# A change to a kernel

A Trainium2 kernel in raw Bass. Each change is traced through the code before it is run; then its result is given, and at the end why.

## The inputs

From the reference program:

~~~python
D_MODEL = 1024
BATCH = 1
SEQ = 1024
DEPTH = 1
DEC_BATCH = 8
DEC_SEQ = 8
PAST_LEN = 1024
PAGE_SIZE = 128
HG_HEADS = 4
HG_DK = 128
HG_DV = 128
HG_KW = HG_HEADS * HG_DK
HG_WIDTH = HG_HEADS * HG_DV
HG_CHUNK = 32
FOX_HEADS = 8
FOX_DH = 64
FOX_WIDTH = FOX_HEADS * FOX_DH
Q_BLOCK = 128
D_FF = 4 * D_MODEL
N_BRANCH = 2
N_MOD = 6
RMS_EPS = 1e-6
SPLIT_SIZES = (HG_KW, HG_KW, HG_WIDTH, HG_WIDTH, FOX_WIDTH, FOX_WIDTH, FOX_WIDTH, FOX_HEADS, N_BRANCH * D_MODEL)
IN_COLS = sum(SPLIT_SIZES)
SPLIT_IDX = [int(i) for i in np.cumsum(SPLIT_SIZES)[:-1]]
kernel_name = "hybrid_hgrn2_fox_adaln_step"
_drawn_inputs = setup_inputs
def setup_inputs(seed: int = 0) -> dict:
    key = jax.random.key(seed)
    ks = jax.random.split(key, 32)
    f32 = jnp.float32
    def nrm(k, shape, scale):
        return jax.random.normal(k, shape, f32) * scale
    n_pages = PAST_LEN // PAGE_SIZE
    n_used = DEC_BATCH * n_pages
    n_phys = n_used + max(1, n_used // 4)
    page_table = jax.random.permutation(ks[0], n_phys)[:n_used].reshape(DEC_BATCH, n_pages).astype(jnp.int32)
    return {
        'x_prompt': nrm(ks[1], (BATCH, SEQ, D_MODEL), 1.0),
        'x_sample': nrm(ks[2], (DEC_BATCH, DEC_SEQ, D_MODEL), 1.0),
        'c_prompt': nrm(ks[3], (BATCH, D_MODEL), 1.0),
        'c_sample': nrm(ks[4], (DEC_BATCH, D_MODEL), 1.0),
        'cache_k': nrm(ks[5], (DEPTH, n_phys, PAGE_SIZE, FOX_HEADS, FOX_DH), 1.0),
        'cache_v': nrm(ks[6], (DEPTH, n_phys, PAGE_SIZE, FOX_HEADS, FOX_DH), 1.0),
        'cache_logf': jax.nn.log_sigmoid(2.0 + nrm(ks[7], (DEPTH, n_phys, PAGE_SIZE, FOX_HEADS), 1.0)),
        'state_hgrn': nrm(ks[8], (DEPTH, DEC_BATCH, HG_HEADS, HG_DK, HG_DV), 0.5),
        'page_table': page_table,
        'ada_w': nrm(ks[9], (DEPTH, D_MODEL, N_MOD * D_MODEL), 0.5 * D_MODEL ** -0.5),
        'ada_b': nrm(ks[10], (DEPTH, N_MOD * D_MODEL), 0.02),
        'norm_mix_pre': 1.0 + nrm(ks[11], (DEPTH, D_MODEL), 0.02),
        'norm_mix_post': 1.0 + nrm(ks[12], (DEPTH, D_MODEL), 0.02),
        'norm_mlp_pre': 1.0 + nrm(ks[13], (DEPTH, D_MODEL), 0.02),
        'norm_mlp_post': 1.0 + nrm(ks[14], (DEPTH, D_MODEL), 0.02),
        'w_in': nrm(ks[15], (DEPTH, D_MODEL, IN_COLS), D_MODEL ** -0.5),
        'hgrn_lower_bounds': nrm(ks[16], (DEPTH + 1, HG_KW), 0.1),
        'hgrn_onorm': 1.0 + nrm(ks[17], (DEPTH, HG_DV), 0.02),
        'fox_b_f': 2.0 + nrm(ks[18], (DEPTH, FOX_HEADS), 0.1),
        'w_br_h': nrm(ks[19], (DEPTH, HG_WIDTH, D_MODEL), HG_WIDTH ** -0.5),
        'w_br_f': nrm(ks[20], (DEPTH, FOX_WIDTH, D_MODEL), FOX_WIDTH ** -0.5),
        'w_out': nrm(ks[21], (DEPTH, D_MODEL, D_MODEL), D_MODEL ** -0.5),
        'w_mlp_up': nrm(ks[22], (DEPTH, D_MODEL, D_FF), D_MODEL ** -0.5),
        'w_mlp_down': nrm(ks[23], (DEPTH, D_FF, D_MODEL), D_FF ** -0.5),
    }
def setup_inputs(seed=0):
    import zlib
    import numpy as np
    out = dict(_drawn_inputs(seed))
    spreads = {}
    factors = {'norm_mix_pre': 2.936,
     'norm_mix_post': 62.491,
     'norm_mlp_pre': 80.337,
     'norm_mlp_post': 113.319,
     'hgrn_onorm': 23.368,
     'cache_v': 2.953,
     'cache_logf': 64.0,
     'cache_k': 3.017}
    for name, (base, spread) in spreads.items():
        noise = np.random.default_rng([zlib.crc32(name.encode()), seed]).standard_normal(out[name].shape)
        drawn = base * np.exp(spread * noise) if base else spread * noise
        out[name] = __import__('jax').numpy.asarray(drawn.astype(out[name].dtype))
    for name, factor in factors.items():
        out[name] = (out[name] * factor).astype(out[name].dtype)
    return out
~~~

## The kernel

This version passes the check below. Parts that the changes do not touch are left out, as marked.

~~~python
from contextlib import ExitStack
import concourse.bass as bass
from concourse import mybir
F32 = mybir.dt.float32
F32R = mybir.dt.float32r
BF16 = mybir.dt.bfloat16
I32 = mybir.dt.int32
ALU = mybir.AluOpType
ACT = mybir.ActivationFunctionType
AX = mybir.AxisListType.X
P = 128
NEG = -1e30
EPS = 1e-6
HG_CHUNK = 32
def build_layer(nc, x_prompt, x_sample, c_prompt, c_sample, cache_k, cache_v, cache_logf, state_hgrn, page_table,
# ... lines 16 to 30 left out
    FF = w_mlp_up.shape[2]
# ... lines 32 to 37 left out
    H = T // 4
    HS = TS // 4
    NHB = FF // (8 * P)
# ... lines 41 to 62 left out
    yp_v = y_prompt[0].rearrange("(t p) n -> p t n", p=P)
    ys_v = y_sample.rearrange("b l n -> (b l) n")
# ... lines 65 to 71 left out
    with ExitStack() as ctx:
# ... lines 73 to 76 left out
        def laid_over(name, at, n, dt=F32):
# ... lines 78 to 128 left out
        def cut_r(at, n, rows=P):
# ... lines 130 to 189 left out
        y_ready, y_sq, y_rstd, x1_ready, x1_sq, x1_rstd, rows_calc, rows_tr, rows_stored, rows_landed = map(
            sem, ("y_ready", "y_sq", "y_rstd", "x1_ready", "x1_sq", "x1_rstd", "rows_calc", "rows_tr", "rows_stored",
                  "rows_landed"))
# ... lines 193 to 195 left out
        fin_scaled, fin_stored, fin_sample, fin_eps, merged_split = map(
            sem, ("fin_scaled", "fin_stored", "fin_sample", "fin_eps", "merged_split"))
        mw_landed = [sem(f"mw_landed{i}") for i in range(2)]
        mw_summed, mw_hi, mw_lo, prod_done, act_cp, fin_first, dve_read, y_added = map(
            sem, ("mw_summed", "mw_hi", "mw_lo", "prod_done", "act_cp", "fin_first", "dve_read", "y_added"))
# ... lines 201 to 206 left out
        def phase_end(eng, me, k, wait=True):
# ... lines 208 to 344 left out
        def tokens_of(v, s):
# ... lines 346 to 350 left out
            return v.rearrange(spread, c=H)[..., H - HS:H]
# ... lines 352 to 366 left out
        yT = words(29800, 4, 4, H)
# ... lines 368 to 371 left out
        C12, C11, C22, C21 = range(4)
        CELL = {(0, 0): C11, (0, 1): C12, (1, 0): C21, (1, 1): C22}
        U_AT = [36456 + 14 * H * k for k in range(4)]
# ... lines 375 to 378 left out
        NQ = 16 * NHB
        NF = 5
        def job_list():
            yield "U", 0, 0, 0
            for g in range(2):
                for b in range(NHB):
                    for p in range(1, 4):
                        yield "U", g, b, p
                    if b < NHB - 1:
                        yield "U", g, b + 1, 0
                    elif g == 0:
                        yield "U", 1, 0, 0
                    for p in range(4):
                        yield "D", g, b, p
        JOBS = list(job_list())
        assert len(JOBS) == NQ
        def up_count(g, b, p):
            return 16 * g + 4 * b + p
        STEPS = [4 if kind == "U" else 7 for kind, g, b, p in JOBS]
        FIRST = [sum(STEPS[0:q]) for q in range(NQ + 1)]
        PRODUCTS = [(q, i) for q in range(NQ) for i in range(STEPS[q])]
        DOWN_NO = [sum(kind == "D" for kind, g, b, p in JOBS[0:q]) for q in range(NQ + 1)]
        EVICTED = [(q, i) for q in range(NQ) for i in range(4 if JOBS[q][0] == "U" else 7)]
        FIRST_BANK = FIRST
        def block_end(e):
            return FIRST[JOBS.index(("D", e // 16, e // 4 % 4, 3)) + 1]
        def finished_in(q):
            if q and JOBS[q - 1][0] == "U" and q - 1 != LAST_UP and JOBS[q][0] == "U":
                return JOBS[q - 1]
            if q > 4 and JOBS[q - 1][0] == "D" and JOBS[q][0] == "U":
                return JOBS[q - 5]
            return None
        LAST_UP = max(q for q in range(NQ) if JOBS[q][0] == "U")
        def act_evictions(q):
            return 4 * (q - DOWN_NO[q]) + DOWN_NO[q]
        def job_bank(m):
            return bank((4, 5, 2, 3, 0, 1)[m % 6], 0, H)
        def weight_of(n):
            q, i = PRODUCTS[n]
            raw = mw_raw[q % 2]
            if JOBS[q][0] == "U":
                return raw[:, i // 2, 4 * (i % 2):4 * (i % 2) + 4, :]
# ... lines 421 to 427 stand in the diff
        post2_p = [words(U_AT[3], 1024), words(17408, 1024)]
# ... lines 429 to 434 stand in the diff
            at = 512 * FIN_BANK[g][f]
            return psum[0:fin_rows(f), at:at + 1024]
        def pt_column(e, kb):
            low = (e // 2 + 1) // 2
            return 2048 + P * kb if kb < low else 2560 + P * (kb - low)
        def score_span(a):
            n = P * (a // 2 + 1)
            return 1024 * (a % 2) + (0 if n <= 512 else 512 - n // 2), n
        def by_batch(ap):
            return ap.rearrange("p (b l) -> p b l", l=LS)
        def per_batch(v, d):
            return v[:, d, 1:NC].unsqueeze(2).broadcast_to([P, NB, LS])
        block = ctx.enter_context(nc.Block())
        @block.sync
        def _(sp):
            sp.dma_start(c_rows[0:KD, :], c_prompt[0].rearrange("(k p) -> k p", p=P)).then_inc(c_landed, 16)
            sp.dma_start(c_rows[KD:NC * KD, :], c_sample.rearrange("b (k p) -> (b k) p", p=P)).then_inc(c_landed, 16)
            for t in range(0, NT, 2):
                sp.dma_start(xall[:, t, :], xp_v[:, t, :]).then_inc(x_landed[t // 2], 16)
            sp.sem_inc(raw_landed[0], 16)
            def load_ada(k):
                sp.dma_start(ada_ring[k % 6], ada_v[:, k, 0:2048]).then_inc(ada_landed[k % 6], 16)
            def load(n, slot, src, width=P):
                if not (isinstance(n, int) and n < 2):
                    sp.wait_ge(w_lo_ready, n - 1)
                    if not isinstance(n, int):
                        past_waits(sp, "sp")
                sp.dma_start(w_raw[:, slot, :].rearrange("p (k n) -> p k n", n=width), src)\
                    .then_inc(raw_landed[slot], 16)
            for k in range(4):
                load_ada(k)
# ... lines 466 to 479 left out
            def load_page(page, dst, src, landed, t):
                sp.dma_start(dst[:, t, :], src[bass.ds(page[t], 1), :, :].rearrange("a p n -> p (a n)"))\
                    .then_inc(landed[t // (NPG // 2)], 16)
            def load_pages(page, dst, src, landed, part):
                for t in range(NPG // 2 * part, NPG // 2 * part + NPG // 2):
                    load_page(page, dst, src, landed, t)
# ... lines 486 to 547 left out
            def load_weights(q):
                kind, g, b, p = JOBS[q]
                if q >= 2:
                    sp.wait_ge(mw_lo, FIRST[q - 1])
                for half in (1, 0):
                    if kind == "U":
                        at = P * (8 * b + 4 * half + p)
                        src = w_up_v[:, :, at:at + P]
                    else:
                        at = P * (4 * half + p)
                        src = w_dn_v[:, 8 * b:8 * b + 8, at:at + P]
                    sp.dma_start(mw_raw[q % 2][:, half, :, :], src).then_inc(mw_landed[q % 2], 16)
            def load_post2(g):
                sp.dma_start(post2_p[g].rearrange("p (d x) -> p d x", x=P),
                             rows_of[0, 3].unsqueeze(0).broadcast_to([P, KD, P])).then_inc(rows_landed, 16)
                for i in range(NB // 2):
                    sp.dma_start(post2_s[g][LS * i:LS * i + LS, :].rearrange("p (d x) -> p d x", x=P),
                                 rows_of[1 + 4 * g + i, 3].unsqueeze(0).broadcast_to([LS, KD, P]))\
                        .then_inc(rows_landed, 16)
            sp.wait_ge(w_lo_ready, U_OUT + KD)
            load_weights(0)
            for s in range(NT + 1):
                r = token_rows(s)
                if s == NT:
                    sp.wait_ge(y_ready, NT + 1)
                    load_weights(1)
                sp.wait_ge(x1_ready, s + 1)
                sp.dma_start(yp_v[:, ORDER[s], :] if r == P else ys_v, x_tok[s % 3][0:r, :]).then_inc(x_stored[s % 3], 16)
                if s + 3 < NT + 1:
                    sp.wait_ge(x_stored[s % 3], 16 * (s // 3 + 1))
                    sp.wait_ge(h2_scaled, s + 1)
                    load_x(s + 3)
            for q in range(2, NQ):
                load_weights(q)
                if q == A_DONE + 1:
                    sp.wait_ge(rows_stored, 64 + 32)
                    sp.wait_ge(prod_done, FIRST[A_DONE])
                    load_post2(0)
# ... lines 586 to 592 stand in the diff
            for f in (3, 4):
                sp.dma_start(x1_last[f], rows_out(1, f)).then_inc(x_landed[3], 16)
            for f in (3, 4):
                sp.wait_ge(x1_ready, NT + 1 + f - 2)
                sp.dma_start(rows_out(1, f), fin_tok[1][f]).then_inc(x_stored[f - 3], 16)
            for i in range(2):
                sp.wait_ge(x_stored[i], 16 * (NT + 1) // 3 + 16)
            sp.wait_ge(fin_stored, 16 * (2 * NF - 3))
        @block.gpsimd
        def _(pool):
            pool.memset(ident[:, :], 0.0)
            pool.drain()
            pool.affine_select(out=ident[:, :], in_=ident[:, :], compare_op=ALU.not_equal, fill=1.0, base=0,
                               pattern=[[-1, P]], channel_multiplier=1)
            pool.drain().then_inc(consts, 1)
            pool.memset(causal_neg[:, :], 0.0)
            pool.memset(ones[:, :], 1.0)
            pool.memset(tile_mask[:, :], 1.0)
            pool.memset(chunk_mask_s[:, :], 1.0)
            pool.memset(batch_mask[:, :], 1.0)
            pool.memset(new_neg_room[:, :], NEG)
            pool.memset(not_after[:, :, :], 1.0)
            pool.memset(pick_cols[:, :], 0.0)
            pool.memset(neg_pick_s[:, :], 0.0)
            pool.memset(half[:, :], -0.5)
            pool.drain()
            pool.affine_select(out=causal_neg[:, :], in_=causal_neg[:, :], compare_op=ALU.is_ge, fill=NEG, base=0,
                               pattern=[[-1, P]], channel_multiplier=1)
            def keep(ap, base, pattern, mul, fill):
                pool.affine_select(out=ap, in_=ap, compare_op=ALU.is_ge, fill=fill, base=base, pattern=pattern,
                                   channel_multiplier=mul)
            def chunks_only(ap, n, c):
# ... lines 625 to 717 left out
            with pool.Fori(0, HH) as h:
# ... lines 719 to 724 left out
                for c in (1, 0):
                    nc.gpsimd.tensor_tensor(to_end[:, :, c:c + 1], to_end[:, :, c + 1:c + 2], decay_of(c + 1), ALU.mult)
                    pool.drain()
                nc.gpsimd.tensor_tensor(tile_decay.unsqueeze(2), to_end[:, :, 0:1], decay_of(0), ALU.mult)
# ... lines 729 to 762 left out
                if i % 4 == 1 and 0 <= d < KD - 2:
                    pool.wait_ge(br_ready, 2 * d + 2)
                    load_br(d + 2, d % 2)
            phase_end(pool, "pool", 5)
            def rstd(cell, done):
                nc.gpsimd.tensor_scalar(cell, cell, EPS, None, ALU.add)
                pool.drain()
                nc.gpsimd.tensor_tensor(cell, cell, half[0:cell.shape[0], 0:1], ALU.pow).then_inc(done, 1)
            def y_scale(s):
                pool.wait_ge(y_sq, s + 1)
                rstd(stat[0:token_rows(s), s:s + 1], y_rstd)
            def x1_scale(s):
                pool.wait_ge(x1_sq, s + 1)
                rstd(stat2[0:token_rows(s), s:s + 1], x1_rstd)
            def add_shift(s):
                r = token_rows(s)
                pool.wait_ge(h2_scaled, s + 1)
                nc.gpsimd.tensor_add(y_tok[s % 3][0:r, :], y_tok[s % 3][0:r, :],
                                     (rows_p if r == P else rows_s)[2][0:r, :])
                pool.drain().then_inc(h2_raw, 1)
            pool.wait_ge(rows_landed, 16 * 3 * (NB + 1))
            for s in range(4):
                y_scale(s)
            for s in range(3):
                x1_scale(s)
            for s in range(3):
                add_shift(s)
            y_scale(4)
            for s in range(3, NT + 1):
                x1_scale(s)
                if s < NT:
                    add_shift(s)
# ... lines 795 to 801 stand in the diff
            def fin_scale(g, f):
                pool.wait_ge(y_sq, NT + 1 + NF * g + f + 1)
                cell = stat[0:fin_rows(f), f:f + 1]
                nc.gpsimd.tensor_scalar(cell, cell, EPS, None, ALU.add).then_inc(fin_eps, 1)
                pool.wait_ge(fin_eps, NF * g + f + 1)
# ... lines 807 to 813 stand in the diff
                pool.wait_ge(x_stored[i], 16 * (NT + 1) // 3)
            sample_columns(0)
            for f in range(NF):
                fin_scale(0, f)
                fin_store(0, f)
            sample_columns(1)
            fin_scale(1, 0)
            fin_scale(1, 1)
            for f in range(2, NF):
                fin_scale(1, f)
                fin_store(1, f - 2)
        @block.scalar
        def _(act):
            copy, ACTIVATE = nc.scalar.copy, nc.scalar.activation
            def hi(base, per, it, j):
                n, slot, landed = number(base, per, it, j)
                split_hi(act, n, slot, landed)
            for t in range(1, NT, 2):
                act.dma_start(xall[:, t, :], xp_v[:, t, :]).then_inc(x_landed[t // 2], 16)
            act.dma_start(xs_tile, xs_v).then_inc(xs_landed, 16)
            def rows(at, n, src):
                act.dma_start(vec_rows[at:at + n, :], src).then_inc(vecs_landed, 16)
            rows(V_AB, NM, ada_b[0].rearrange("(k p) -> k p", p=P))
            rows(V_N1, KD, norm_mix_pre[0].rearrange("(k p) -> k p", p=P))
            rows(V_P1, KD, norm_mix_post[0].rearrange("(k p) -> k p", p=P))
            rows(V_N2, KD, norm_mlp_pre[0].rearrange("(k p) -> k p", p=P))
            rows(V_P2, KD, norm_mlp_post[0].rearrange("(k p) -> k p", p=P))
            rows(V_ON, 1, hgrn_onorm)
            rows(V_L0, 2 * HH, hgrn_lower_bounds[0:2].rearrange("r (h p) -> (r h) p", p=P))
            act.dma_start(fox_b[:, :], fox_b_f.rearrange("a h -> h a")).then_inc(vecs_landed, 16)
            act.dma_start(ff_w, w_in_v[:, :, O_FF:O_FF + FH]).then_inc(vecs_landed, 16)
            act.sem_inc(w_hi_ready, 1)
# ... lines 846 to 896 left out
            def heads(it, first=False):
                for gg in range(2):
                    g = 2 * it + gg
                    for j, (dst, scale) in enumerate(((fkT, 1.0), (fqT, float(DH) ** -0.5), (fvT, 1.0))):
# ... lines 901 to 909 left out
                        ACTIVATE(dst, acc(slot), ACT.Copy, scale=scale)
# ... lines 911 to 1000 left out
            def merged_high(d):
                for dst, src in zip(merged_parts(0, d), merged_source(d)):
                    ACTIVATE(dst, src, ACT.Copy).then_inc(h_raw, 1)
            def merge_pair(it, first=False, last=False):
                for dd in range(2):
                    for j, dst in enumerate((gate_h, gate_f)):
# ... lines 1007 to 1010 left out
                        ACTIVATE(dst, acc(1 if first and dd == 0 and j == 0 else 0), ACT.Sigmoid).then_inc(acc_read, 1)
# ... lines 1012 to 1044 left out
            def high_part(s):
                act.wait_ge(h_tr, NT + s + 1)
                src = h2_cols(s)
                if ORDER[s] == NT:
                    src = src.rearrange("p k (j c) -> p k j c", c=HS)
# ... lines 1050 to 1088 left out
            def up_high(job, top):
# ... lines 1090 to 1095 left out
                if e >= 16 and b == 0 and p == 3:
                    act.wait_ge(fin_scaled, NF)
# ... lines 1098 to 1105 left out
                    act.wait_ge(u_squared, 2 * e + 2)
                    ACTIVATE(ub_h[p], u_new[:, 1:4, :], ACT.Copy).then_inc(u_high, 1)
            def copy_out(q):
                d = DOWN_NO[q]
                act.wait_ge(prod_done, FIRST[q] + 1)
                if d >= 2:
                    act.wait_ge(y_added, d - 1)
                if d == 16:
                    act.wait_ge(fin_stored, 16 * (NF - 1))
                ACTIVATE(job_copy[d % 2][:, C11, :], job_bank(FIRST_BANK[q]), ACT.Copy).then_inc(act_cp, 1)
            def relu_out(q, tile):
                _, g, b, p = JOBS[q]
                act.wait_ge(prod_done, FIRST[q] + 2 * tile + 2)
                act.wait_ge(u_split, 2 * up_count(g, b, p))
                for half in range(2):
                    ACTIVATE(u_new[:, CELL[tile, half], :], job_bank(FIRST_BANK[q] + 2 * tile + half), ACT.Relu)\
                        .then_inc(act_cp, 1)
            def square(job, tile):
                _, g, b, p = job
                act.wait_ge(u_squared, 2 * up_count(g, b, p) + tile)
                act.drain()
                cells = u_new[:, 2 * tile:2 * tile + 2, :]
                ACTIVATE(cells, cells, ACT.Square).then_inc(u_squared, 1)
            def fin_squares(g, f):
                act.wait_ge(y_ready, NT + 1 + NF * g + f + 1)
                r = fin_rows(f)
                ACTIVATE(fin_tok[g][f], fin_psum(g, f), ACT.Square, scale=1.0 / 32.0, accum_out=stat[0:r, f:f + 1])
                act.drain().then_inc(y_sq, 1)
            for n, (q, i) in enumerate(PRODUCTS):
                up, p = JOBS[q][0] == "U", JOBS[q][3]
                if not up and i == 0:
                    copy_out(q)
# ... lines 1138 to 1151 stand in the diff
                    up_high(JOBS[q], False)
                    up_high(JOBS[q], True)
                if n == 1:
                    high_part(8)
                if n == 9:
                    act.wait_ge(rows_tr, 2)
                    ACTIVATE(post2_T, bank(7, 0, P, rows=KD * NC), ACT.Copy)
                    act.drain()
                    act.dma_start(rows_dram[:, 3, :], post2_T).then_inc(rows_stored, 16)
            for f in range(NF):
                fin_squares(1, f)
        @block.vector
        def _(dve):
            v = nc.vector
            def lo(base, per, it, j):
                n, slot, _ = number(base, per, it, j)
                split_lo(dve, n, slot)
            v.memset(stat[:, :], 1.0)
            v.memset(c_pad, 0.0)
            dve.drain().then_inc(dve_consts_ready, 1)
            dve.sem_inc(w_lo_ready, 1)
            dve.sem_inc(o_copied, 1)
            dve.wait_ge(x_norm, 1)
            v.tensor_scalar(stat[:, :], stat[:, :], 1.0 / D, EPS, ALU.mult, ALU.add).then_inc(x_norm, 1)
            dve.wait_ge(x_norm, 3)
            for t in range(NT):
                v.tensor_scalar(xall[:, t, :], xall[:, t, :], stat[:, t:t + 1], None, ALU.mult).then_inc(x_scaled, 1)
            v.tensor_scalar(xs_tile, xs_tile, stat[0:TS, NT:NT + 1], None, ALU.mult).then_inc(x_scaled, 1)
            dve.wait_ge(vecs_copied, 1)
            v.tensor_sub(lb_diff[:, :], vec[:, V_L0:V_L0 + HH], vec[:, V_L1:V_L1 + HH])
            v.tensor_scalar(new_neg_own, bank(6, P, P + LS).unsqueeze(1).broadcast_to([P, NB, LS]), -NEG, NEG,
                            ALU.mult, ALU.add)
# ... lines 1184 to 1190 left out
            def times_norm(dst, row, weight, plus_one):
                w = vec[:, weight:weight + KD].unsqueeze(2).broadcast_to([P, KD, NC])
                v.scalar_tensor_tensor(dst[:, :, :], mod[:, row * KD:row * KD + KD, :], 1.0 if plus_one else 0.0, w,
                                       ALU.add, ALU.mult)
# ... lines 1195 to 1198 left out
            v.tensor_tensor(hs_tmp, bank(1).rearrange("p (d b l) -> p d b l", b=NB, l=LS),
                            pre1[:, :, 1:NC].unsqueeze(3).broadcast_to([P, KD, NB, LS]), ALU.mult)
# ... lines 1201 to 1204 left out
            def h_tile(d):
                if d >= 3:
                    dve.wait_ge(ff_used, d - 2)
                v.tensor_scalar(h_f32[d % 3][:, 0:L], x_cols[:, d, 0:L], pre1[:, d, 0:1], mod[:, d, 0:1], ALU.mult,
# ... lines 1209 to 1224 left out
            def log_forget():
# ... lines 1226 to 1231 left out
                v.tensor_tensor_scan(lf_d, scan_ones[0:FH, :], lf_T[:, 0:L], 0.0, ALU.mult, ALU.add)
# ... lines 1233 to 1242 left out
            def token_copy(g, i, src, dst):
                dve.wait_ge(tok_tr, 6 * g + i + 1)
                v.tensor_copy(dst, src).then_inc(tok_copied, 1)
# ... lines 1246 to 1309 left out
            v.tensor_tensor_scan(d_past[:, 0:PAST], scan_ones, psum[0:TS, 1536:1536 + PAST], 0.0, ALU.mult,
# ... lines 1311 to 1313 left out
            v.tensor_tensor_scan(d_past[:, PAST:PAST + LS], scan_ones[:, 0:LS], d_past[:, PAST:PAST + LS],
                                 d_past[:, PAST - 1:PAST], ALU.mult, ALU.add)
# ... lines 1316 to 1320 left out
            def queries(b):
                for i in range(2):
                    v.tensor_copy(sQ[64 * i:64 * i + 64, :, LS * i:LS * i + LS],
                                  q_new[64 * i:64 * i + 64, :, bass.ds(b * LS, LS)])
                    v.tensor_scalar(pick[64 * i:64 * i + 64, :], neg_pick_s[:, :], batch_mask[:, bass.ds(b, 1)], None,
                                    ALU.mult)
# ... lines 1327 to 1345 left out
            def sample(b, first=False, last=False, before_last=False):
# ... lines 1347 to 1362 left out
                v.tensor_scalar(sO, bank(7, 0, P), rinv[:, 0:1], None, ALU.mult).then_inc(so_copied, 1)
# ... lines 1364 to 1379 left out
            def head(h, last=False):
                dve.wait_ge(acc_read, 4 * h + (U_HG + 1))
                om, lbh = omlb[:, bass.ds(h, 1)], lb[:, bass.ds(h, 1)]
                v.tensor_tensor(hK, hK, om.broadcast_to([P, T]), ALU.mult)
                v.tensor_tensor(hF, hF, om.broadcast_to([P, T]), ALU.mult)
# ... lines 1385 to 1388 left out
                v.tensor_tensor_scan(hB, reset[:, :], hF, 0.0, ALU.mult, ALU.add).then_inc(fb_ready, 1)
# ... lines 1390 to 1395 left out
                v.tensor_tensor(hK[:, 0:L].rearrange("p (n c) -> p n c", c=HG_CHUNK),
                                hN[:, 0:L].rearrange("p (n c) -> p n c", c=HG_CHUNK),
                                chunk_ends(hE[:, 0:L], HG_CHUNK), ALU.mult)
                v.tensor_tensor(by_batch(hK[:, L:T]), by_batch(hN[:, L:T]), chunk_ends(hE[:, L:T], LS), ALU.mult)
# ... lines 1400 to 1403 left out
                v.tensor_tensor(kE.rearrange("p (t c x) -> p t c x", c=CP, x=HG_CHUNK),
                                hK[:, 0:L].rearrange("p (t c x) -> p t c x", c=CP, x=HG_CHUNK),
                                to_end.unsqueeze(3).broadcast_to([P, NT, CP, HG_CHUNK]), ALU.mult)
                dve.drain().then_inc(hg_ops, 1)
                v.tensor_tensor(q_from1[:, :, HG_CHUNK:2 * HG_CHUNK], in_tiles(hQ[:, 0:L], 3, 4),
                                decay_of(2).broadcast_to([P, NT, HG_CHUNK]), ALU.mult)
                dve.drain()
                dve.wait_ge(hg_prep, 2 * h + 2)
                v.tensor_tensor(q_from0[:, :, HG_CHUNK:3 * HG_CHUNK], q_from1,
                                decay_of(1).broadcast_to([P, NT, 2 * HG_CHUNK]), ALU.mult)
                dve.drain()
                v.tensor_tensor(in_tiles(qS, 1, 4), q_from0, decay_of(0).broadcast_to([P, NT, 3 * HG_CHUNK]), ALU.mult)
# ... lines 1416 to 1427 left out
                v.tensor_tensor(kd_by_b, h_kdtok[0:TS, NT, :].unsqueeze(1).broadcast_to([TS, NB, DK]),
                                batch_mask[:, :].unsqueeze(2).broadcast_to([TS, NB, DK]), ALU.mult)
                dve.drain().then_inc(masked_ready, 1)
                for t in range(NT):
# ... lines 1432 to 1440 left out
                    v.scalar_tensor_tensor(states[(t + 1) % 4], states[t % 4], tile_decay[:, t:t + 1],
                                           bank(t % 2, 0, P), ALU.mult, ALU.add).then_inc(s_ready, 1)
# ... lines 1443 to 1449 left out
                for b in range(NB):
                    end = L + LS * (b + 1) - 1
                    v.scalar_tensor_tensor(s_states[:, b, :], s_states[:, b, :], hE[:, end:end + 1],
                                           psum[:, P * b:P * b + P], ALU.mult, ALU.add)
                dve.drain().then_inc(s_new_ready, 1)
                dve.wait_ge(hss_ready, h + 1)
                v.tensor_scalar(h_ms, h_ms, 1.0 / DV, EPS, ALU.mult, ALU.add).then_inc(hms_ready, 1)
                dve.wait_ge(hrstd, h + 1)
                v.tensor_tensor(h_otok[:, 0:NT, :], h_otok[:, 0:NT, :],
                                h_ms[:, 0:NT].unsqueeze(2).broadcast_to([P, NT, DV]), ALU.mult)
                v.tensor_scalar(h_otok[0:TS, NT, :], h_otok[0:TS, NT, :], h_ms[0:TS, NT:NT + 1], None, ALU.mult)
# ... lines 1461 to 1463 left out
                for i, (a, b, src) in enumerate(((L, T, bank(2, 0, TS)), (0, L, psum[:, 3072:3072 + L]))):
                    dve.wait_ge(ho_tr, 2 * h + i + 1)
                    v.scalar_tensor_tensor(mixed_head[:, a:b], src, vec[:, V_ON:V_ON + 1], hS[:, a:b], ALU.mult,
                                           ALU.mult).then_inc(ho_mixed, 1)
# ... lines 1468 to 1478 left out
            def merge_pair(it, first=False, last=False):
                for dd in range(2):
# ... lines 1481 to 1484 left out
                    dst = merged[:, bass.ds(d, 1), :].rearrange("p a b -> p (a b)")
# ... lines 1486 to 1489 left out
                    for j, (out, gate) in enumerate(((dst, gate_h), (gate_f, gate_f))):
# ... lines 1491 to 1498 left out
                    v.tensor_add(dst, dst, gate_f)
# ... lines 1500 to 1522 left out
            def y_normed(s):
# ... lines 1524 to 1527 left out
                v.scalar_tensor_tensor(y_tok[s % 3][0:r, :], psum[0:r, y_out(s):y_out(s) + 1024], stat[0:r, s:s + 1],
                                       rows_for(s)[0][0:r, :], ALU.mult, ALU.mult).then_inc(acc_read, 1)
# ... lines 1530 to 1535 left out
            def x1_normed(s):
                r = token_rows(s)
                dve.wait_ge(x1_rstd, s + 1)
                v.scalar_tensor_tensor(y_tok[s % 3][0:r, :], x_tok[s % 3][0:r, :], stat2[0:r, s:s + 1],
                                       rows_for(s)[1][0:r, :], ALU.mult, ALU.mult)
                dve.drain().then_inc(h2_scaled, 1)
            def low_part(s):
                dve.wait_ge(h2_hi, s + 1)
                src = h2_cols(s)
                if ORDER[s] == NT:
                    src = src.rearrange("p k (j c) -> p k j c", c=HS)
                v.tensor_sub(tokens_of(h_lo, s), src, tokens_of(h_hi, s).bitcast(F32)).then_inc(h_split, 1)
            def weight_sum(q, j):
                raw = mw_raw[q % 2]
                dve.wait_ge(mw_landed[q % 2], 32 * (q // 2 + 1))
                if DOWN_NO[q]:
                    before = max(r for r in range(q) if JOBS[r][0] == "D")
                    dve.wait_ge(mw_lo, FIRST[before] + (1, 2, 4, 5)[j] + 1)
                if DOWN_NO[q] == 16 and j == 0:
                    dve.wait_ge(fin_stored, 16 * (NF - 1))
# ... lines 1556 to 1601 left out
                e = up_count(g, b, p)
                if top:
                    dve.wait_ge(u_high, 2 * e + 2)
                    v.tensor_sub(ut_l[p], u_new[:, 4:8, :], ut_h[p].bitcast(F32)).then_inc(u_split, 1)
                else:
                    dve.wait_ge(u_high, 2 * e + 1)
                    v.tensor_sub(ub_l[p], u_new[:, 1:4, :], ub_h[p].bitcast(F32)).then_inc(u_split, 1)
            def combine(job, part):
                _, g, b, p = job
                e = up_count(g, b, p)
                dve.wait_ge(u_squared, 2 * e + (1 if part == 0 else 2))
                if part >= 2:
                    dve.wait_ge(u_combined, 4 * e + (1, 3)[part - 2])
                dst, x, y = ((4, 0, 1), (5, 2, 0), (6, 2, 4), (7, 3, 6))[part]
                v.tensor_sub(u_new[:, dst, :], u_new[:, x, :], u_new[:, y, :]).then_inc(u_combined, 1)
            def output(q, i):
                kind, g, b, p = JOBS[q]
                d = DOWN_NO[q]
                n, cells, u2 = FIRST[q], job_copy[d % 2], job_u2[d % 2]
                out = yT[:, p, :, :] if b == 0 else cells
                dve.wait_ge(prod_done, n + i + 1)
                if i == 2:
                    dve.wait_ge(act_cp, act_evictions(q) + 1)
                    if b == 0 and p == 0:
                        if g:
                            dve.wait_ge(y_ready, NT + 1 + NF)
                        else:
                            dve.wait_ge(rows_stored, 64 + 32)
                    v.tensor_add(u2, cells[:, C11, :], job_bank(n + 2)).then_inc(dve_read, 1)
                if i == 3:
                    v.tensor_add(out[:, C11, :], cells[:, C11, :], job_bank(n + 3)).then_inc(dve_read, 1)
                    dve.wait_ge(dve_read, 8 * d + 1)
# ... lines 1634 to 1646 stand in the diff
                    else:
                        dve.sem_inc(y_added, 1)
            def fin_tile(g, f):
                dve.wait_ge(rows_landed, 16 * (3 * (NB + 1) + (1 + NB // 2) * (g + 1)))
# ... lines 1651 to 1658 stand in the diff
                    if JOBS[q - 1][0] == "U":
                        for part in range(4):
                            combine(JOBS[q - 1], part)
                    up_low(finished_in(q), False)
                    up_low(finished_in(q), True)
                if not up and i >= 2:
                    output(q, i)
                if not up and p == 3 and q - 4 != LAST_UP and i in (1, 2, 3, 4):
                    combine(JOBS[q - 4], i - 1)
                at = (0, 1, 2, 3) if up else (0, 1, 3, 4)
                if i in at and q + 1 < NQ and JOBS[q + 1][0] == "D":
                    weight_sum(q + 1, at.index(i))
                if q == LAST_UP and i == 3:
                    for part in range(4):
                        combine(JOBS[q], part)
                if n - 1 in FIN_AT:
                    fin_tile(0, FIN_AT.index(n - 1))
                if n + RING < len(PRODUCTS):
                    weight_low(n + RING)
                if q == LAST_UP and i == 3:
                    up_low(JOBS[q], False)
                    up_low(JOBS[q], True)
                if n == 0:
                    x1_normed(8)
                    v.tensor_add(y_tok[2], y_tok[2], rows_p[2])
                    dve.drain().then_inc(h2_raw, 1)
                if n == 1:
                    low_part(8)
            for f in range(NF):
                fin_tile(1, f)
                if f >= 3:
                    dve.wait_ge(x_landed[3], 32 + 32)
                    v.tensor_add(fin_tok[1][f], fin_tok[1][f], x1_last[f])
                    dve.drain().then_inc(x1_ready, 1)
        @block.tensor
        def _(pe):
            mm, tr = nc.tensor.matmul, nc.tensor.transpose
            c_cols = c_act[:, :].rearrange("p (c k) -> p k c", k=KD)
            pe.wait_ge(consts, 1)
            pe.wait_ge(c_landed, 32)
            tr(bank(7, 0, NC * KD), c_rows[:, :], ident[0:NC * KD, 0:NC * KD]).then_inc(vecs_tr, 1)
            pe.wait_ge(c_ready, 1)
            def mod_tile(k):
                pe.wait_ge(ada_landed[k % 6], 16 * (k // 6) + 16)
                for c in range(4):
                    last = mm(bank(0)[32 * c:32 * c + 32, :], c_pad[:, k, :], ada_ring[k % 6][:, 512 * c:512 * c + 512],
                              start=(k == 0), stop=(k == KD - 1))
                last.then_inc(ada_used, 1)
            def x_tile(t):
                pe.wait_ge(x_scaled, t + 1)
                if t >= 2:
                    pe.wait_ge(h_copied, t - 1)
                for d in range(KD):
                    last = tr(psum[:, 1024 + 1024 * (t % 2) + P * d:1024 + 1024 * (t % 2) + P * d + P],
                              xall[:, t, P * d:P * d + P], ident[:, :])
                last.then_inc(h_tr, 1)
            mod_tile(0)
            mod_tile(1)
            x_tile(0)
            x_tile(1)
            mod_tile(2)
            x_tile(2)
            x_tile(3)
            pe.wait_ge(consts, 2)
            pe.wait_ge(vecs_landed, 16 * 9)
            tr(bank(6, P, P + LS), not_after[:, :, :].rearrange("p h q -> p (h q)"), ident[0:LS, 0:LS])
# ... lines 1725 to 1751 left out
            def heads(it, first=False):
                for gg in range(2):
                    g = 2 * it + gg
                    def four(src, dst, first):
                        for t in range(4):
                            last = tr(bank(dst, P * t, P * t + P), src[:, P * (first + t):P * (first + t) + P],
# ... lines 1758 to 2113 left out
            def bank_free(m):
                if m >= 6:
# ... lines 2116 to 2120 left out
                    else:
                        pe.wait_ge(dve_read, 8 * DOWN_NO[q] + (None, 6, 1, 2, 4, 5, 7)[i])
# ... lines 2123 to 2128 left out
                if part == 0:
                    for half in range(2):
                        bank_free(FIRST_BANK[q] + 2 * tile + half)
                for k in range(4):
                    for w, m in ((ring_hi, h_hi), (ring_hi, h_lo), (ring_lo, h_hi)):
                        for half in range(2):
                            at = H * (2 * g + half)
                            last = mm(outs[half], w[n % RING][:, k, :], m[:, 4 * part + k, at:at + H],
                                      start=(part == 0 and k == 0 and w is ring_hi and m is h_hi),
                                      stop=(part == 1 and k == 3 and w is ring_lo))
                last.then_inc(prod_done, 1)
            def down_steps(n, first, last):
                q, i = PRODUCTS[n]
                top, at = down_piece[i]
                high, low = (ut_h, ut_l) if top else (ub_h, ub_l)
                for k in range(first, last):
                    for w, m in ((ring_hi, high), (ring_hi, low), (ring_lo, high)):
                        done = mm(job_bank(FIRST_BANK[q] + i), w[n % RING][:, k, :], m[k][:, at, :],
                                  start=(k == 0 and w is ring_hi and m is high), stop=(k == 3 and w is ring_lo))
                return done
            def down_product(n):
                q, i = PRODUCTS[n]
                _, g, b, p = JOBS[q]
                early = RING if q == LAST_UP + 1 else 0
                for j in range(early if i == 0 else 0):
                    pe.wait_ge(mw_lo, n + j + 1)
                    bank_free(FIRST_BANK[q] + j)
                    down_steps(n + j, 0, 3)
                if i >= early:
                    pe.wait_ge(mw_lo, n + 1)
                    bank_free(FIRST_BANK[q] + i)
                if p == 0 and i < 2:
# ... lines 2161 to 2169 stand in the diff
                    pe.wait_ge(fin_scaled, NF + 1)
                if f == 4:
# ... lines 2172 to 2178 stand in the diff
            for n, (q, i) in enumerate(PRODUCTS):
                if n in (2, 4):
                    pe.wait_ge(acc_read, U_OUT + 7 + n // 2)
                if JOBS[q][0] == "U":
                    if JOBS[q][1:] == (1, 0, 0):
                        pe.wait_ge(h_split, KD + NT + 1)
                    up_product(n)
                else:
                    down_product(n)
                if n == 0:
                    h2_transposed(7)
                if n == 4:
                    h2_transposed(8)
                if n == 8:
                    pe.wait_ge(h_split, KD + NT + 1)
                    pe.wait_ge(rows_calc, 2)
                    tr(bank(7, 0, P, rows=KD * NC), post2[:, :, :].rearrange("p d i -> p (d i)"), ident[:, :])\
                        .then_inc(rows_tr, 1)
                if n in FIN_AT:
                    fin_transposed(0, FIN_AT.index(n))
            for f in range(NF):
                fin_transposed(1, f)
_INS = ['x_prompt', 'x_sample', 'c_prompt', 'c_sample', 'cache_k', 'cache_v', 'cache_logf', 'state_hgrn', 'page_table',
        'ada_w', 'ada_b', 'norm_mix_pre', 'norm_mix_post', 'norm_mlp_pre', 'norm_mlp_post', 'w_in',
        'hgrn_lower_bounds', 'hgrn_onorm', 'fox_b_f', 'w_br_h', 'w_br_f', 'w_out', 'w_mlp_up', 'w_mlp_down']
def kernel(**inputs):
    import numpy as _np
    import concourse.bacc as _bacc
    from concourse import mybir as _mybir
    from concourse.bass_utils import run_bass_kernel_spmd as _run
    xp, xs, ck, st = (inputs[n].shape for n in ('x_prompt', 'x_sample', 'cache_k', 'state_hgrn'))
    heads = (ck[3], ck[4])
# ... lines 2211 to 2223 left out
~~~

## The check

Each version is built for the chip and then run in the instruction-level simulator with its race detector on. The run must end, and the outputs must be finite and agree with the reference within bounds. A version can fail by a data race, a semaphore race, a deadlock, NaN or inf, wrong values, a read of memory that it has not written, or a refusal by the build. The simulator fills memory that was never written with NaN and refuses most reads of bytes that still belong to an earlier tile.

## Change 1, to the kernel above

~~~diff
--- before.py
+++ after.py
@@ -421,7 +421,9 @@
             return (raw[:, 0, 0:4, :], w_sum[0], w_sum[1], raw[:, 0, 4:8, :], w_sum[2], w_sum[3], raw[:, 1, 4:8, :])[i]
         A_DONE = JOBS.index(("D", 0, NHB - 1, 3)) + 1
         FIN_AT = [FIRST[A_DONE] + 2 * f for f in range(NF)]
-        FIN_BANK = [[6, 6, 6, 6, 6], [6, 4, 2, 0, 6]]
+        LAST_BANKS = [(4, 5, 2, 3, 0, 1)[(FIRST[NQ] - 1 - back) % 6] for back in range(6)]
+        LATE = sorted((0, 2, 4), key=lambda at: -min(LAST_BANKS.index(at), LAST_BANKS.index(at + 1)))
+        FIN_BANK = [[6, 6, 6, 6, 6], [6, LATE[0], LATE[1], LATE[2], 6]]
         fin_tok = [[words(at, 1024, rows=P if f < 4 else 2 * HS)
                     for f, at in enumerate((U_AT[2], 23680, 23680 + 4 * H, 26632, 51688))],
                    [words(U_AT[0] + 1024 * f, 1024, rows=P if f < 4 else 2 * HS) for f in range(NF)]]
@@ -429,6 +431,8 @@
         post2_s = [words(U_AT[3] + 1024, 1024, rows=2 * HS), words(18432, 1024, rows=2 * HS)]
         x1_last = {3: words(27752, 1024), 4: words(28776, 1024, rows=2 * HS)}
         y_samples = words(52712, KD, 2, HS)
+        def fin_tile_at(g, f):
+            return f if g == 0 else (2, 3, 0, 1, 4)[f]
         def fin_rows(f):
             return P if f < 4 else 2 * HS
         def fin_psum(g, f):
@@ -586,7 +590,7 @@
             sp.wait_ge(mw_lo, FIRST[NQ - 1])
             load_post2(1)
             def rows_out(g, f):
-                return yp_v[:, 4 * g + f, :] if f < 4 else ys_v[2 * HS * g:2 * HS * (g + 1), :]
+                return yp_v[:, 4 * g + fin_tile_at(g, f), :] if f < 4 else ys_v[2 * HS * g:2 * HS * (g + 1), :]
             for i in range(3):
                 sp.wait_ge(x_stored[i], 16 * (NT + 1) // 3)
             sp.wait_ge(mw_lo, FIRST[NQ])
@@ -795,7 +799,7 @@
                 if s != 4 and s + (2 if s == 3 else 1) <= NT:
                     y_scale(s + (2 if s == 3 else 1))
             def sample_columns(g):
-                pool.wait_ge(y_added, 4 * NHB * (g + 1))
+                pool.wait_ge(y_added, 4 * NHB * (g + 1) + g)
                 for (upper, half), cell in CELL.items():
                     pool.tensor_copy(y_samples[:, 4 * upper:4 * upper + 4, half, :], yT[:, :, cell, H - HS:H])
                 pool.drain().then_inc(fin_sample, 1)
@@ -807,7 +811,7 @@
                 nc.gpsimd.tensor_tensor(cell, cell, half[0:fin_rows(f), 0:1], ALU.pow).then_inc(y_rstd, 1)
             def fin_store(g, f):
                 pool.wait_ge(fin_scaled, NF * g + f + 1)
-                dst = yp_v[:, 4 * g + f, :] if f < 4 else ys_v[2 * HS * g:2 * HS * (g + 1), :]
+                dst = yp_v[:, 4 * g + fin_tile_at(g, f), :] if f < 4 else ys_v[2 * HS * g:2 * HS * (g + 1), :]
                 pool.dma_start(dst, fin_tok[g][f], accum_op=ALU.add)\
                     .then_inc(fin_first if g == 0 and f == 0 else fin_stored, 16)
             for i in range(3):
@@ -1138,14 +1142,14 @@
                 if i == 0 and finished_in(q):
                     up_high(finished_in(q), False)
                     up_high(finished_in(q), True)
+                if n - 1 in FIN_AT:
+                    fin_squares(0, FIN_AT.index(n - 1))
                 if up and i % 2 == 1:
                     relu_out(q, i // 2)
                     if JOBS[q + 1][0] == "U" or q == LAST_UP:
                         square(JOBS[q], i // 2)
                 if not up and p == 0 and q - 1 != LAST_UP and i in (1, 2):
                     square(JOBS[q - 1], i - 1)
-                if n - 1 in FIN_AT:
-                    fin_squares(0, FIN_AT.index(n - 1))
                 if n + RING < len(PRODUCTS):
                     weight_high(n + RING)
                 if q == LAST_UP and i == 3:
@@ -1634,13 +1638,25 @@
                     v.tensor_add(cells[:, C12, :], u2, job_bank(n + 1)).then_inc(dve_read, 1)
                 if i == 4:
                     v.tensor_add(cells[:, C21, :], u2, job_bank(n + 4)).then_inc(dve_read, 1)
+                    if q == NQ - 1:
+                        dve.wait_ge(dve_read, 8 * d + 2)
+                        v.tensor_add(yT[:, p, C11, :], yT[:, p, C11, :], cells[:, C11, :])
                 if i == 5:
                     dve.wait_ge(dve_read, 8 * d + 3)
                     v.tensor_add(out[:, C12, :], cells[:, C12, :], job_bank(n + 5)).then_inc(dve_read, 1)
                     dve.wait_ge(dve_read, 8 * d + 4)
                     v.tensor_add(out[:, C22, :], cells[:, C21, :], job_bank(n + 1)).then_inc(dve_read, 1)
+                    if q == NQ - 1:
+                        dve.wait_ge(dve_read, 8 * d + 5)
+                        v.tensor_add(yT[:, p, C12, :], yT[:, p, C12, :], cells[:, C12, :])
+                        dve.wait_ge(dve_read, 8 * d + 6)
+                        v.tensor_add(yT[:, p, C22, :], yT[:, p, C22, :], cells[:, C22, :]).then_inc(y_added, 1)
                 if i == 6:
                     v.tensor_add(out[:, C21, :], cells[:, C21, :], job_bank(n + 6)).then_inc(dve_read, 1)
+                    if q == NQ - 1:
+                        dve.wait_ge(dve_read, 8 * d + 7)
+                        v.tensor_add(yT[:, p, C21, :], yT[:, p, C21, :], cells[:, C21, :]).then_inc(y_added, 1)
+                        return
                     dve.drain().then_inc(dve_read, 1)
                     if b:
                         v.tensor_add(yT[:, p, :, :], yT[:, p, :, :], cells).then_inc(y_added, 1)
@@ -1651,8 +1667,7 @@
                 dve.wait_ge(y_rstd, NT + 1 + NF * g + f + 1)
                 r = fin_rows(f)
                 v.scalar_tensor_tensor(fin_tok[g][f], fin_psum(g, f), stat[0:r, f:f + 1],
-                                       (post2_p if f < 4 else post2_s)[g], ALU.mult, ALU.mult)
-                dve.drain().then_inc(fin_scaled, 1)
+                                       (post2_p if f < 4 else post2_s)[g], ALU.mult, ALU.mult).then_inc(fin_scaled, 1)
             for n, (q, i) in enumerate(PRODUCTS):
                 up, p = JOBS[q][0] == "U", JOBS[q][3]
                 if i == 0 and finished_in(q):
@@ -2161,9 +2176,11 @@
                     pe.wait_ge(u_split, 2 * up_count(g, b, 4) - 1 + i)
                 down_steps(n, 3 if i < early else 0, 4).then_inc(prod_done, 1)
             def fin_transposed(g, f):
-                at = 512 * FIN_BANK[g][f]
+                at, t = 512 * FIN_BANK[g][f], fin_tile_at(g, f)
                 if f == 0:
                     pe.wait_ge(y_added, 4 * NHB * (g + 1))
+                if g == 1 and f == 2:
+                    pe.wait_ge(y_added, 4 * NHB * 2 + 1)
                 if g == 0 and f > 0:
                     pe.wait_ge(fin_scaled, f)
                 if g == 1 and f == 4:
@@ -2172,7 +2189,7 @@
                     pe.wait_ge(fin_sample, g + 1)
                 for c in range(KD):
                     src = y_samples[:, c, :, :].rearrange("p h c -> p (h c)") if f == 4 else \
-                        yT[:, c % 4, CELL[c // 4, f // 2], P * (f % 2):P * (f % 2) + P]
+                        yT[:, c % 4, CELL[c // 4, t // 2], P * (t % 2):P * (t % 2) + P]
                     last = tr(psum[0:fin_rows(f), at + P * c:at + P * c + P], src, ident[:, :])
                 last.then_inc(y_ready, 1)
             pe.wait_ge(h_split, KD + 7)
~~~

### Trace

1. The diff, hunk by hunk.
 - `LAST_BANKS`, `LATE`, `FIN_BANK[1]`: PSUM bank pairs of the second half's final tiles.
 - `fin_tile_at`: for g = 1 the order becomes 2, 3, 0, 1, 4.
 - `rows_out` and `fin_store`: DRAM rows follow that order.
 - `sample_columns`: waits for `y_added` 16 and 33 instead of 16 and 32.
 - ACT: `fin_squares(0, ...)` moves ahead of `relu_out` and `square`.
 - `output`: for q = NQ-1 the addition into `yT` is split by cell, with `y_added` incremented twice and a return before the drain.
 - `fin_tile`: the drain goes, and `fin_scaled` is attached to the `scalar_tensor_tensor`.
 - `fin_transposed`: reads tile t, and gains a wait for `y_added` 33 at g = 1, f = 2.

2. Sizes. T = 1024 + 64 = 1088, H = 272, HS = 16, NHB = 4 and NQ = 64, with 32 U jobs of 4 products and 32 D jobs of 7. FIRST[64] = 128 + 224 = 352. The last job is q = 63 with n = 345 and d = 31.

3. Banks. 351 % 6 = 3, so going backwards from product 351 the banks are 3, 2, 5, 4, 1, 0. The minima are 4 for pair (0,1), 0 for pair (2,3) and 2 for pair (4,5). Sorted by the negative, LATE = [0, 4, 2] and FIN_BANK[1] = [6, 0, 4, 2, 6]. Products i = 0..6 of job 63 lie in banks 3, 0, 1, 4, 5, 2, 3.

4. Does a transpose overwrite a product not yet read? Tile f = 1 takes banks 0 and 1. Bank 0 holds product n+1, last read by the C22 addition at i = 5, and bank 1 holds n+2, read at i = 2. PE passes `pe.wait_ge(y_added, 4 * NHB * (g + 1))` = 32. Jobs d = 0..30 give 31, and the 32nd increment is on the `yT` C22 addition, which follows `dve.wait_ge(dve_read, 8 * d + 6)`. That wait covers the C22 read. Tile f = 2 takes banks 4 and 5, read at i = 3 and 4. Tile f = 3 takes banks 2 and 3. Bank 3 is read at i = 6, and the wait for 33 at f = 2 stands before it. The bank order closes.

5. `dve_read` in job 63, relative to 248: u2 gives 1, C11 gives 2, C12 partial gives 3, C21 partial 4, C12 final 5, C22 final 6, C21 final 7. With b = 3, `out` is `cells`. The new additions wait for 2, 5, 6 and 7, each the increment of the cell it reads. Of the `dve_read` increments, the return skips only the eighth. The PE waits printed in `bank_free` reach at most 8 * 31 + 7 = 255, and 255 is reached. The counts close.

6. Which `yT` cells do the early tiles read? For f = 0, 1, t = 2, 3, so `t // 2` = 1 gives C12 and C22. For f = 2, 3 it gives C11 and C21. Value 32 is on the C22 addition; the C12 addition stands one DVE instruction earlier with no increment of its own. The wait for 6 does not cover it. ScalarE and VectorE queues are strict FIFO in the Trainium skill (PSUM page), yet that describes the queue, and whether the detector takes C22's completion as C12's is not settled here. This stays a possible weakness. C21 carries 33 itself, and C11 has several waited additions after it.

7. Pool's `sample_columns(1)` reads all four cells at 33, the last increment, so a count of 32 + 1 is right. For g = 0 it stays 16. `copy_out` needs at most 30. No `y_added` wait is unreachable.

8. DRAM rows. `rows_out(1, 3)` gives tile 4 + 1 = 5, used both for loading `x1_last[3]` and for storing `fin_tok[1][3]`. PE transposes t = 1 for f = 3, the same tokens. Pool's f = 0, 1, 2 go to tiles 6, 7, 4. Together they cover 4, 5, 6, 7 once. The values match.

9. Does the moved ACT block deadlock? FIN_AT = 180, 182, 184, 186, 188. ACT at n = 181 now waits for `y_ready` before `relu_out`. PE issues the transpose right after product 180, needing `y_added` 16 from job 32, already behind DVE. Its next transpose, at n = 182, needs `fin_scaled` 1, from DVE at n = 181, from Pool's `y_rstd`, from ACT's squares at n = 181. None of these waits for the `relu_out` at 181. For f = 2 at n = 185 the chain runs through `fin_scaled` 2, produced by DVE at 183, after ACT's squares at 183. DVE's `up_low` at n = 184 uses `up_high`, which ACT still issues at i = 0 ahead of the squares. The printed lines show no cycle.

10. The removed drain. Before, `fin_tile` ended in `dve.drain().then_inc(fin_scaled, 1)`. Now the increment rides on the writing instruction. For PE and Pool that is a completion signal: PE reuses bank 6 after `fin_scaled`, and Pool's `fin_store` waits for NF * g + f + 1. Those consumers close.

11. Is there a consumer on DVE itself? The tail loop runs `fin_tile(1, f)`, then for f >= 3 `dve.wait_ge(x_landed[3], 32 + 32)` and `v.tensor_add(fin_tok[1][f], fin_tok[1][f], x1_last[f])`. At f = 3 the addition reads the 1024 columns of `fin_tok[1][3]` that the immediately preceding DVE instruction wrote. The wait between them counts only DMA arrivals, which do not depend on this write. There is no `dve.wait_ge(fin_scaled, NF + 4)` and no drain. The later `dve.drain().then_inc(x1_ready, 1)` stands after the read.

12. Can the engine's own order cover it? The Trainium skill's VectorE page says the automatic pipeline flush does not make a same-engine read-after-write safe: without a semaphore the tail of a freshly written tile was read stale. On that page an intervening DVE op removed the stale read, but a semaphore wait is a sequencer matter and not such an op. The same read and overwrite recur at f = 4, on 32 rows. The removed drain was the only order between these two accesses.

13. Ranking. Certain on every schedule: the unordered write and read of `fin_tok[1][3]`, then of `fin_tok[1][4]`, on VectorE. Possible and earlier: the C12 addition signalled only through C22, which would be of the same kind. Banks, counts, rows and ACT order all close. The forecast is a data race report, caused by dropping the drain in `fin_tile` while the tail addition still relied on it.

Verdict before the run: it fails with a data race (chance of passing: 5 in 100).

### Result

The version failed with a data race.

~~~text
RaceCondition: Single-core race (core 0)
READ(region3) without proper synchronization with prior op WRITE(region3) which is DVE instruction #1679, but this READ is only synchronized with DVE instructions through #1676.
Prior Instruction I-9324 : DVE TensorScalarPtr wait:S[y_rstd]>=18 out=[dt.float32@region3_set+3072:[[16576, 128], [1, 1024]]] in=[dt.float32@psum_set+1024:[[4096, 128], [1, 1024]], dt.float32@stat_set+3:[[9, 128], [1, 1]], dt.float32@region0_set:[[6144, 128], [1, 1024]]] op0=AluOpType.mult reverse0=False op1=AluOpType.mult reverse1=False apply_transpose=False is_tensor_scalar_addr=False is_scalar_tensor_tensor=True is_tensor_tensor_scan=False negate_second_output=False  update:S[fin_scaled]++1
Current Instruction I-9326 : DVE TensorTensor wait:S[x_landed3]>=64 out=[dt.float32@region3_set+3072:[[16576, 128], [1, 1024]]] in=[dt.float32@region3_set+3072:[[16576, 128], [1, 1024]], dt.float32@region2_set+1176:[[9880, 128], [1, 1024]]] op=AluOpType.add 
~~~

## Trying a fix

Step 11 found it, at f = 3: I-9324 (#1679) is the `scalar_tensor_tensor` of `fin_tile`, incrementing `fin_scaled`. I-9326 is the `tensor_add` that reads the same region3 columns from 3072, waiting only for `x_landed3` 64. A wait for this tile's `fin_scaled` count is needed.

~~~diff
--- before.py
+++ after.py
@@ -1704,4 +1704,5 @@
                 if f >= 3:
                     dve.wait_ge(x_landed[3], 32 + 32)
+                    dve.wait_ge(fin_scaled, NF + f + 1)
                     v.tensor_add(fin_tok[1][f], fin_tok[1][f], x1_last[f])
                     dve.drain().then_inc(x1_ready, 1)
~~~

The first half contributes five `fin_scaled` increments and tile f is number NF + f + 1, so the waits are for 9 and 10. Both increments come from VectorE instructions already issued, so no deadlock arises. The wait orders the read and the overwrite after the scaling. The transposes of tiles 0 to 3 had already run without a report on C12. What remains is a hidden fault at f = 4 or in the final stores, which seems unlikely. Chance of passing: 93 in 100.

The patched version passed the check.

The pass confirms that the wait for `NF + f + 1` orders the pair at f = 3; the patched version was not run on a chip. The run does not test f = 4 without its wait. The patch cures the fault and keeps every line of the change. It adds the wait at f = 3 and 4 alone, where VectorE reads and overwrites its own result.

## Why change 1 failed

The rule that decides the case is that engine order does not make a same-engine read-after-write safe. It comes from the Trainium skill's VectorE page, which measured stale tails on trn2 when neither a semaphore nor an intervening op stood between the two, so a chip could be harmed too; this kernel was not run there. Before the change, the drain at the end of `fin_tile` protected these lines.

The trace in hindsight. The forecast before the run was right, and by the right cause. Step 11 decided it, with step 12 supplying the rule; both hold. Step 5 leaned on partly unprinted `bank_free` lines, but only for an upper bound. The other fault named in steps 6 and 13, C12 signalled only through C22's increment, is also in the patched version, so the checker accepts it; that settles nothing about the chip. The pass also settles, for the checker, the bank order, the counts and the moved ACT block. The same pair at f = 4 is likely a race too; the message names only f = 3.

To carry over. When a drain that carries an increment is replaced by an increment on the writing instruction, look for every later read or overwrite, on the same engine, of what the drain covered. Check that each is still ordered after the write, by a wait that implies this write's completion or by another drain; a wait on an unrelated semaphore does not do it.
